# A change to a kernel

A Trainium2 kernel in Tile. Each change is traced through the code before it is run; then its result is given, and at the end why.

## The inputs

From the reference program:

~~~python
D_MODEL = 1024
BATCH = 1
SEQ = 512
DEPTH = 1
CHUNK = 64
MIX_WIDTH = D_MODEL
CONV_W = MIX_WIDTH // 2
LRU_W = MIX_WIDTH - CONV_W
N_CONV_HEADS = 8
N_LRU_HEADS = 8
CONV_HD = CONV_W // N_CONV_HEADS
LRU_HD = LRU_W // N_LRU_HEADS
SHORT_CONV_K = 3
LRU_CONV_K = 4
LRU_C = 8.0
N_IN = 3 * CONV_W + 2 * LRU_W
PEER_HEADS = 8
PEER_TOPK = 16
N_KEYS = 128
N_EXPERTS = N_KEYS * N_KEYS
PEER_DK = 128
PEER_DK_HALF = PEER_DK // 2
PEER_BLOCK = 128
EPS = 1e-6
kernel_name = "hybrid_conv_rglru_peer_adaln_block"
_drawn_inputs = setup_inputs
def setup_inputs(seed: int = 0) -> dict:
    key = jax.random.key(seed)
    ks = jax.random.split(key, 24)
    f32 = jnp.float32
    L = DEPTH
    def nrm(k, shape, scale):
        return jax.random.normal(k, shape, f32) * scale
    a8 = jax.random.uniform(ks[13], (L, N_LRU_HEADS, LRU_HD), f32, 0.9, 0.999)
    a_base = a8 ** (1.0 / LRU_C)
    lru_lambda = jnp.log(a_base) - jnp.log1p(-a_base)
    return {
        "x": nrm(ks[0], (BATCH, SEQ, D_MODEL), 1.0),
        "c": nrm(ks[1], (BATCH, D_MODEL), 1.0),
        "w_ada": nrm(ks[2], (L, D_MODEL, 6 * D_MODEL), 0.5 * D_MODEL ** -0.5),
        "b_ada": nrm(ks[3], (L, 6 * D_MODEL), 0.02),
        "norm1_g": 1.0 + nrm(ks[4], (L, D_MODEL), 0.02),
        "w_in": nrm(ks[5], (L, D_MODEL, N_IN), D_MODEL ** -0.5),
        "conv_a_w": nrm(ks[6], (L, SHORT_CONV_K, CONV_W), SHORT_CONV_K ** -0.5),
        "conv_b_w": nrm(ks[7], (L, LRU_CONV_K, LRU_W), LRU_CONV_K ** -0.5),
        "conv_b_b": nrm(ks[8], (L, LRU_W), 0.02),
        "w_r": nrm(ks[9], (L, N_LRU_HEADS, LRU_HD, LRU_HD), LRU_HD ** -0.5),
        "b_r": nrm(ks[10], (L, N_LRU_HEADS, LRU_HD), 0.02),
        "w_i": nrm(ks[11], (L, N_LRU_HEADS, LRU_HD, LRU_HD), LRU_HD ** -0.5),
        "b_i": nrm(ks[12], (L, N_LRU_HEADS, LRU_HD), 0.02),
        "lru_lambda": lru_lambda,
        "gn_a": 1.0 + nrm(ks[14], (L, CONV_W), 0.02),
        "gn_b": 1.0 + nrm(ks[15], (L, LRU_W), 0.02),
        "w_out": nrm(ks[16], (L, MIX_WIDTH, D_MODEL), MIX_WIDTH ** -0.5),
        "norm2_g": 1.0 + nrm(ks[17], (L, D_MODEL), 0.02),
        "w_q": nrm(ks[18], (L, D_MODEL, PEER_HEADS * PEER_DK), D_MODEL ** -0.5),
        "sub_keys": nrm(ks[19], (L, PEER_HEADS, 2, N_KEYS, PEER_DK_HALF), PEER_DK_HALF ** -0.5),
        "expert_u": nrm(ks[20], (L, N_EXPERTS, D_MODEL), D_MODEL ** -0.5),
        "expert_v": nrm(ks[21], (L, N_EXPERTS, D_MODEL), PEER_HEADS ** -0.5),
        "final_g": 1.0 + nrm(ks[22], (D_MODEL,), 0.02),
    }
def setup_inputs(seed=0):
    import zlib
    import numpy as np
    out = dict(_drawn_inputs(seed))
    spreads = {}
    factors = {'norm1_g': 5.495,
     'conv_b_b': 3.281,
     'b_r': 53.912,
     'b_i': 48.931,
     'gn_a': 22.112,
     'gn_b': 53.321,
     'norm2_g': 29.417,
     'final_g': 22.299}
    for name, (base, spread) in spreads.items():
        noise = np.random.default_rng([zlib.crc32(name.encode()), seed]).standard_normal(out[name].shape)
        drawn = base * np.exp(spread * noise) if base else spread * noise
        out[name] = __import__('jax').numpy.asarray(drawn.astype(out[name].dtype))
    for name, factor in factors.items():
        out[name] = (out[name] * factor).astype(out[name].dtype)
    return out
~~~

## The kernel

This version passes the check below. Parts that the changes do not touch are left out, as marked.

~~~python
from contextlib import ExitStack
from itertools import chain, cycle
import concourse.bass as bass
import concourse.tile as tile
from concourse import mybir
from concourse._compat import with_exitstack
F32 = mybir.dt.float32
FR = mybir.dt.float32r
F16 = mybir.dt.float16
I32 = mybir.dt.int32
U32 = mybir.dt.uint32
AF = mybir.ActivationFunctionType
OP = mybir.AluOpType
AX = mybir.AxisListType
T = 512
D = 1024
KB = 8
NT = 4
NE = 128
EPS = 1e-6
SMALL = {}
_off = 0
# ... lines 23 to 26 left out
NSMALL = _off
@with_exitstack
def block_kernel(ctx, tc, xT, small, w_ada1, w_ada, b_ada, w_in, w_r, w_i, w_out, w_q, keys, uT, u, v, final_g, out):
    nc = tc.nc
    PS = bass.MemoryType.PSUM
    const = ctx.enter_context(tc.tile_pool(name="const", bufs=1))
    persist = ctx.enter_context(tc.tile_pool(name="persist", bufs=1))
    wring = ctx.enter_context(tc.tile_pool(name="wring", bufs=2))
    dram = ctx.enter_context(tc.tile_pool(name="dram", bufs=1, space=bass.MemoryType.DRAM))
    def sm(name, lo=0, n=None):
        o, w = SMALL[name]
        return small_sb[:, o + lo:o + lo + (w if n is None else n)]
    small_sb = const.tile([128, NSMALL], F32, name="small_sb")
    nc.sync.dma_start(small_sb, small)
    boot = ExitStack()
    ii = boot.enter_context(tc.tile_pool(name="boot", bufs=1)).tile([128, 128], I32, name="ii")
    nc.gpsimd.iota(ii, pattern=[[1, 128]], base=0, channel_multiplier=-1)
    ident = const.tile([128, 128], F32, name="ident")
    nc.vector.tensor_scalar(ident, ii, 0.0, None, op0=OP.is_equal)
    boot.close()
    iota = const.tile([128, 128], F32, name="iota")
    nc.gpsimd.iota(iota, pattern=[[1, 128]], base=0, channel_multiplier=0, allow_small_or_imprecise_dtypes=True)
    ones = const.tile([128, 1], F32, name="ones")
    nc.vector.memset(ones, 1.0)
    hind = const.tile([128, 2], F32, name="hind")
# ... lines 52 to 54 left out
    sel2 = const.tile([128, XB], F32, name="sel2")
    nc.vector.tensor_add(sel2, ident[:, 0:XB], ident[:, XB:2 * XB])
    h2 = persist.tile([128, 2, KB, T], FR, name="h2")
    h2h, h2l = h2[:, 0], h2[:, 1]
    def load_w(src):
        raw = wring.tile([128, KB, 128], F32, name="wraw", bufs=WR)
        nc.sync.dma_start(raw, src)
        return raw
    def high(raw):
        hi = wring.tile([128, KB, 128], FR, name="whi", bufs=WB)
        nc.scalar.activation(hi, raw, AF.Copy)
        return hi
    def low(raw, hi):
        lo = wring.tile([128, KB, 128], FR, name="wlo", bufs=WB)
        nc.vector.tensor_sub(lo, raw, hi.bitcast(F32))
        return lo
    def split_w(raw):
        hi = high(raw)
        return hi, low(raw, hi)
    def mm3(ps, hi, lo, xh, xl, ks, first, last):
        for k in ks:
            nc.tensor.matmul(ps, hi[:, k, :], xh(k), start=first and k == ks[0], stop=False)
            nc.tensor.matmul(ps, hi[:, k, :], xl(k), start=False, stop=False)
            nc.tensor.matmul(ps, lo[:, k, :], xh(k), start=False, stop=last and k == ks[-1])
    pro = ExitStack()
    pers2 = pro.enter_context(tc.tile_pool(name="pers2", bufs=1))
    xs = pers2.tile([128, KB, T], F32, name="xs")
    for k in range(0, KB, 2):
        nc.sync.dma_start(xs[:, k:k + 2, :], xT[k * 128:(k + 2) * 128, :].rearrange("(k p) t -> p k t", p=128))
    keys_sb = pers2.tile([128, 8, 128], F32, name="keys_sb")
    psA = pro.enter_context(tc.tile_pool(name="psA", bufs=1, space=PS))
    psZ = pro.enter_context(tc.tile_pool(name="psZ", bufs=1, space=PS))
    sq_pool = pro.enter_context(tc.tile_pool(name="sq", bufs=2))
    sqa = pers2.tile([128, T], F32, name="sqa")
    adac = const.tile([128, 48], F32, name="adac")
    def rsqrt_small(dst, src, scale, n):
        m = const.tile([128, 64], F32, name="rs_m")[:, :n]
        t = const.tile([128, 64], F32, name="rs_t")[:, :n]
        nc.vector.tensor_scalar(m, src, scale, EPS, op0=OP.mult, op1=OP.add)
        nc.scalar.activation(t, m, AF.Sqrt)
        nc.vector.reciprocal(dst, t)
        nc.vector.tensor_mul(t, dst, dst)
        nc.vector.tensor_mul(t, t, m)
        nc.vector.tensor_scalar(t, t, -0.5, 1.5, op0=OP.mult, op1=OP.add)
        nc.vector.tensor_mul(dst, dst, t)
# ... lines 100 to 104 left out
    ada_pool = adx.enter_context(tc.tile_pool(name="ada", bufs=2, side="right"))
    def ada_group(g):
        pr = psA.tile([128, T], F32, name="ps_row")
        nc.vector.memset(pr, 0.0)
        for k in range(KB):
            wt = ada_pool.tile([128, 2048], F32, name="wada")
# ... lines 111 to 115 left out
        row = ada_pool.tile([128, T], F32, name="row", bufs=2)
        nc.scalar.activation(row, pr, AF.Copy)
        pc = psA.tile([128, 4, 128], F32, name="ps_row")
# ... lines 119 to 125 left out
    cs = const.tile([128, KB], F32, name="cs")
    nc.scalar.activation(cs, sm("c"), AF.Silu)
    pst = psA.tile([128, NT], F32, name="ps_col")
    def stat(src, first, last):
        for t in range(NT):
            nc.tensor.matmul(pst[:, t:t + 1], src[:, t * 128:(t + 1) * 128], ones,
                             start=first and t == 0, stop=last and t == NT - 1, skip_group_check=True)
    def sq_sum(k, split):
        if k == 0:
            nc.scalar.activation(sqa, xs[:, 0, :], AF.Square)
            return
        sq = sq_pool.tile([128, T], F32, name="sq")
        nc.scalar.activation(sq, xs[:, k, :], AF.Square)
        if k < KB - 1 or not split:
            nc.vector.tensor_add(sqa, sqa, sq)
        if k == KB - 1:
            stat(sqa, True, not split)
            if split:
                stat(sq, False, True)
    def rows_of(ps, rstd):
        for t in range(NT):
            nc.tensor.matmul(ps[:, t * 128:(t + 1) * 128], rstd[:, t:t + 1].to_broadcast([128, 128]), ident,
                             start=True, stop=True)
    for k in range(KB):
        sq_sum(k, False)
    rstd1 = const.tile([128, NT], F32, name="rstd1")
    rsqrt_small(rstd1, pst, 1.0 / D, NT)
    psr = psA.tile([128, T], F32, name="ps_rs")
    rows_of(psr, rstd1)
    a0 = ExitStack()
    ada0 = a0.enter_context(tc.tile_pool(name="ada0", bufs=12))
    xn1 = ada0.tile([128, KB, T], F32, name="xn1", bufs=1)
    def ada_quarter(j):
        pr = psZ.tile([128, 256], F32, name="ps_g", bufs=2)
        nc.vector.memset(pr, 0.0)
        for k2 in range(4):
            wt = ada0.tile([128, 2, 2, 256], F32, name="wada0")
# ... lines 163 to 166 left out
        row = ada0.tile([128, 256], F32, name="row0", bufs=2)
        nc.scalar.activation(row, pr, AF.Copy)
        pc = psA.tile([128, 2, 128], F32, name="ps_row")
# ... lines 170 to 179 left out
    A1 = const.tile([128, KB], F32, name="A1")
    h1h, h1l = h2h, h2l
    def modulate(t1, k, A, B, hh, hl, full=None):
        f = sq_pool.tile([128, T], F32, name="mfull")
        nc.vector.tensor_scalar(f, t1, A[:, k:k + 1], B[:, k:k + 1], op0=OP.mult, op1=OP.add)
        nc.scalar.activation(hh[:, k, :], t1, AF.Identity, scale=A[:, k:k + 1], bias=B[:, k:k + 1])
        nc.vector.tensor_sub(hl[:, k, :], f, hh[:, k, :].bitcast(F32))
        if full is not None:
            full(k, f)
# ... lines 189 to 197 left out
    sp = const.tile([128, 4], F32, name="sp")
    l4 = const.tile([128, 8, 4], F32, name="l4")
    lam = sm("lam")
    z_, tn, e_, w_, w2, ac = (l4[:, i, :] for i in range(6))
    nc.vector.tensor_scalar(z_, lam, -1.0, None, op0=OP.mult)
    nc.vector.tensor_tensor(z_, z_, lam, op=OP.max)
    nc.scalar.activation(tn, z_, AF.Tanh, scale=1.0 / 16)
# ... lines 205 to 208 left out
    for _ in range(3):
# ... lines 210 to 220 left out
    nc.vector.tensor_scalar(ac, ac, 8.0, None, op0=OP.mult)
    nc.vector.scalar_tensor_tensor(sp, z_, 4.0, ac, op0=OP.mult, op1=OP.add)
    g2d = dram.tile([2, 512], F32, name="g2d")
    mx = ExitStack()
    mixp = mx.enter_context(tc.tile_pool(name="mixp", bufs=1))
    ybuf_h = mixp.tile([128, KB, T], FR, name="ybuf_h")
    ybuf_l = mixp.tile([128, KB, T], FR, name="ybuf_l")
    bd = mixp.tile([128, 2, 4, 128], F32, name="bd")
    nc.vector.memset(bd, 0.0)
    def ada_rest():
        for s in range(2):
            for w, wsrc in enumerate((w_r, w_i)):
                nc.sync.dma_start(bd[64 * s:64 * s + 64, w, :, 64 * s:64 * s + 64],
                                  wsrc[s::2].rearrange("h i j -> i h j"))
        yield
        yield from ada_group(1)
        grow = yield from ada_group(2)
        for b in range(2):
            nc.sync.dma_start(g2d[b:b + 1, :], grow[32 * (2 + b):32 * (2 + b) + 1, :])
        nc.sync.dma_start(keys_sb, keys)
        yield
    ada_it = ada_rest()
    mix = mx.enter_context(tc.tile_pool(name="mix", bufs=1))
    hx = lambda k: h1h[:, k, :]
    lx = lambda k: h1l[:, k, :]
    def zblock(n, name):
# ... lines 247 to 254 left out
        ps = psZ.tile([128, T], F32, name=name, bufs=3)
# ... lines 256 to 258 left out
    def head_norm(y, c, g):
        ph = psA.tile([128, NT, 2], F32, name="ps_col")
        sq = sq_pool.tile([128, T], F32, name="sq")
# ... lines 262 to 264 left out
        rs = const.tile([128, 8], F32, name="rs_h", bufs=2)
        rsqrt_small(rs, ph.rearrange("p a c -> p (a c)"), 1.0 / 64, 8)
        pr = psA.tile([128, T], F32, name="ps_row")
# ... lines 268 to 271 left out
        yn = sq_pool.tile([128, T], F32, name="mfull")
# ... lines 273 to 275 left out
    xpad = mix.tile([128, T + 3], F32, name="xpad")
    nc.vector.memset(xpad[:, 0:3], 0.0)
    vpad = mix.tile([128, T + 2], F32, name="vpad")
    nc.vector.memset(vpad[:, 0:2], 0.0)
    pend = []
    for cb in range(4):
# ... lines 282 to 284 left out
        mt = lambda n: mix.tile([128, T], F32, name=n)
        nc.scalar.activation(xpad[:, 3:], px, AF.Copy)
        xc = mt("xc")
        nc.scalar.activation(xc, px, AF.Identity, scale=sm("cbw", cb * 4 + 3, 1), bias=sm("cbb", cb, 1))
# ... lines 289 to 291 left out
        pg = psZ.tile([128, T], F32, name="ps_g", bufs=2)
        nc.tensor.matmul(pg, bd[:, 0, cb, :], xc, start=True, stop=True)
        pi = psZ.tile([128, T], F32, name="ps_g", bufs=2)
        nc.tensor.matmul(pi, bd[:, 1, cb, :], xc, start=True, stop=True)
        r = mt("r")
        nc.scalar.activation(r, pg, AF.Sigmoid, bias=sm("br", cb, 1))
        ig = mt("ig")
        nc.scalar.activation(ig, pi, AF.Sigmoid, bias=sm("bi", cb, 1))
        s = mt("s")
        nc.scalar.activation(s, r, AF.Tanh, scale=sp[:, cb:cb + 1])
# ... lines 302 to 318 left out
        nc.scalar.activation(x2, x2, AF.Tanh, scale=0.7978845608028654)
        nc.vector.scalar_tensor_tensor(x2, x2, 1.0, gr, op0=OP.add, op1=OP.mult)
        y = mix.tile([128, T], F32, name="y", bufs=2)
# ... lines 322 to 324 left out
        cg = mix.tile([128, T], F32, name="cg")
# ... lines 326 to 329 left out
        acc = mix.tile([128, T], F32, name="acc")
# ... lines 331 to 334 left out
        y = mix.tile([128, T], F32, name="y", bufs=2)
# ... lines 336 to 338 left out
    pst = psA.tile([128, NT], F32, name="ps_col")
    kord = [4, 0, 5, 1, 6, 2, 7, 3]
    oraw = {0: load_w(w_out[0]), 1: load_w(w_out[1])}
    for m in range(KB):
# ... lines 343 to 345 left out
        ps = psZ.tile([128, T], F32, name="ps_z", bufs=3)
# ... lines 347 to 351 left out
    qp = pro.enter_context(tc.tile_pool(name="qp", bufs=2))
    x1d = dram.tile([T, D], F32, name="x1d")
    def x1_mm(i):
        t, e = divmod(i, 2)
        pt = psZ.tile([128, 4, 128], F32, name="ps_z", bufs=3)
        for k in range(4):
            nc.tensor.transpose(pt[:, k, :], xs[:, 4 * e + k, t * 128:(t + 1) * 128], ident)
        return i, pt
    def x1_out(i, pt):
        t, e = divmod(i, 2)
        xn = qp.tile([128, T], F32, name="xn")
        nc.scalar.activation(xn, pt, AF.Copy)
        nc.gpsimd.dma_start(x1d[t * 128:(t + 1) * 128, e * 512:(e + 1) * 512], xn)
    rstd2 = const.tile([128, NT], F32, name="rstd2")
    rsqrt_small(rstd2, pst, 1.0 / D, NT)
    x1p = [x1_mm(0)]
    psr2 = psA.tile([128, T], F32, name="ps_rs")
    rows_of(psr2, rstd2)
    x1p += [x1_mm(1), x1_mm(2)]
    A2 = const.tile([128, KB], F32, name="A2")
    nc.vector.scalar_tensor_tensor(A2, adac[:, 32:40], 1.0, sm("n2g"), op0=OP.add, op1=OP.mult)
    h2n = persist.tile([128, D], F32, name="h2n")
    sel = ctx.enter_context(tc.tile_pool(name="sel", bufs=1, side="right"))
    h2b = sel.tile([128, D], F32, name="h2b")
    def full2(k, f):
        if k % 4 == 0:
            tp_cur[:] = [psZ.tile([128, 4, 128], F32, name="ps_g", bufs=2) for _ in range(2)]
        nc.tensor.transpose(tp_cur[0][:, k % 4, :], f[:, 0:128], ident)
        for e in range(2):
            nc.tensor.matmul(tp_cur[1][XB * e:XB * (e + 1), k % 4, :], f[:, 128:128 + XB], ident, start=True, stop=True)
        if k % 4 == 3:
            for dst, src in zip((h2n, h2b), tp_cur):
                nc.scalar.activation(dst[:, (k - 3) * 128:(k + 1) * 128], src, AF.Copy)
    tp_cur = []
    qraw = {0: load_w(w_q[0]), 1: load_w(w_q[1])}
    for k in range(KB):
        t1 = sq_pool.tile([128, T], F32, name="mt1")
# ... lines 389 to 393 left out
    ring = ctx.enter_context(tc.tile_pool(name="ring", bufs=1, side="right"))
    scp = ep.enter_context(tc.tile_pool(name="scp", bufs=1, side="right"))
    top = scp.tile([128, NT, 8, 2, 16], F32, name="top")
    ti = scp.tile([128, NT, 8, 2, 16], U32, name="ti")
    scx = ExitStack()
    scs = scx.enter_context(tc.tile_pool(name="scs", bufs=1, side="right"))
    def top16(two, width, cost):
        reps = [scp.tile([128, 128], F32, name="rep", bufs=2)[:, :width] for _ in two]
# ... lines 402 to 414 left out
    def stage1(heads, tiles):
        for t in tiles:
            for h in heads:
                yield from top16([(top[:, t, h, c], ti[:, t, h, c], sc[h, c][:, t, :]) for c in range(2)], 128, 1000)
    qsp = {}
    early = chain(*(stage1([h], range(NT)) for h in range(HQ)))
    for h in range(8):
# ... lines 422 to 428 left out
        ps = psZ.tile([128, T], F32, name="ps_z", bufs=3)
        mm3(ps, hi, lo, lambda k: h2h[:, k, :], lambda k: h2l[:, k, :], range(KB), True, True)
        qT = qp.tile([128, T], F32, name="qT")
        nc.scalar.activation(qT, ps, AF.Copy)
        pss = [psZ.tile([128, NT, 128], F32, name="ps_g", bufs=2) for c in range(2)]
# ... lines 434 to 437 left out
        for _ in range(6 if h >= 2 else 0):
            next(early, None)
        for c in range(2):
            sc[h, c] = scs.tile([128, NT, 128], F32, name="sc", bufs=SCB)
# ... lines 442 to 446 left out
    NG = (T - 128) // 16
    Gd = {t: dram.tile([8, 128, 128, 16], F32, name=f"Gd{t}") for t in range(1, NT)}
    ND = T - 128
    NU = ND - XB
    rowp = ctx.enter_context(tc.tile_pool(name="rowp", bufs=1))
    topk = ep.enter_context(tc.tile_pool(name="topk", bufs=1))
    psx = ExitStack()
    psE = psx.enter_context(tc.tile_pool(name="psE", bufs=1, space=PS))
    st16 = topk.tile([128, 16], F16, name="st16")
    s16a, s16b = (scp.tile([128, 128], F32, name="rep", bufs=2)[:, 0:16] for _ in range(2))
# ... lines 457 to 462 left out
    io16 = topk.tile([128, 16], F16, name="io16")
    nc.vector.tensor_copy(io16, iota[:, :16])
    io2 = topk.tile([128, 128, 2], F16, name="io2")
    nc.vector.tensor_copy(io2, iota[:, :, None].to_broadcast([128, 128, 2]))
    idx_s = sel.tile([128, 128], I32, name="idx_s")
    g_s = sel.tile([128, 128], F32, name="g_s")
    selT = {}
    idx_b = sel.tile([128, XB], I32, name="idx_b")
    selB = sel.tile([128, 3, XB], F32, name="selB")
    def topk_tile(t):
        cand = topk.tile([128, 8, 16, 16], F16, name="oh").rearrange("p h a b -> p (h a b)").bitcast(F32)
        cand = cand[:, 0:512].rearrange("p (h c) -> p h c", h=8)
        for a, na, nb, o in ((0, 1, 16, 0), (1, 3, 8, 16), (4, 4, 4, 40), (8, 8, 1, 56)):
            shc = [128, 8, na, nb]
            nc.vector.tensor_tensor(cand[:, :, o:o + na * nb].rearrange("p h (a b) -> p h a b", b=nb),
                                    top[:, t, :, 0, a:a + na, None].to_broadcast(shc),
                                    top[:, t, :, 1, None, 0:nb].to_broadcast(shc), op=OP.add)
        tif = topk.tile([128, 8, 2, 16], F16, name="tif")
        nc.vector.tensor_copy(tif, ti[:, t])
        dif = topk.tile([128, 8, 16], F16, name="dif")
# ... lines 483 to 485 left out
        best = topk.tile([128, 8, 16], F32, name="best")
        pos = topk.tile([128, 8, 16], U32, name="pos")
        for h in range(0, 8, 2):
            yield from top16([(best[:, j], pos[:, j], cand[:, j, :]) for j in (h, h + 1)], 64, 700)
        g = g_s.rearrange("p (h k) -> p h k", h=8) if t == 0 else topk.tile([128, 8, 16], F32, name="g")
        nc.vector.tensor_sub(g, best, best[:, :, 0:1].to_broadcast([128, 8, 16]))
        msk = topk.tile([128, 8, 16], U32, name="msk")
        nc.vector.tensor_scalar(msk, pos, 16.0, 2.0, op0=OP.is_lt, op1=OP.mult)
# ... lines 494 to 497 left out
        pf = topk.tile([128, 8, 16], F16, name="pf")
        nc.vector.tensor_copy(pf, pos)
        yield 1350
        shp = [128, 8, 16, 16]
        ij = topk.tile([128, 2, 8, 16], F32, name="ij")
        for w in range(2):
            oh = topk.tile(shp, F16, name="oh")
            if w == 1:
                pf = topk.tile([128, 8, 16], F16, name="pf")
                nc.vector.tensor_copy(pf, msk)
            yield None
            key, ref, cmp, src = ((pf, st16, OP.is_ge, dif), (pf, io16, OP.is_equal, tif[:, :, 1, :]))[w]
            nc.scalar.activation(oh, key[:, :, :, None].to_broadcast(shp), AF.Copy)
            ac[0] += 1930
            if w == 0:
                nc.scalar.activation(g, g, AF.Exp)
            yield None
            nc.vector.tensor_tensor(oh, oh, ref[:, None, None, :].to_broadcast(shp), op=cmp)
            nc.vector.tensor_tensor(oh, oh, src[:, :, None, :].to_broadcast(shp), op=OP.mult)
            yield 2300
            for n in (8, 4, 2):
                nc.vector.tensor_add(oh[:, :, :, 0:n], oh[:, :, :, 0:n], oh[:, :, :, n:2 * n])
            nc.vector.tensor_add(ij[:, w], oh[:, :, :, 0], oh[:, :, :, 1])
            yield 1400
        ssum = topk.tile([128, 8], F32, name="ssum")
        nc.vector.tensor_reduce(ssum, g, axis=AX.X, op=OP.add)
        nc.vector.reciprocal(ssum, ssum)
        nc.vector.tensor_mul(g, g, ssum[:, :, None].to_broadcast([128, 8, 16]))
        if t == 0:
            nc.vector.scalar_tensor_tensor(ij[:, 0], ij[:, 0], 128.0, ij[:, 1], op0=OP.mult, op1=OP.add)
            nc.vector.tensor_copy(idx_s, ij[:, 0].rearrange("p h k -> p (h k)"))
        else:
            yield None
            pt = psE.tile([128, 4, 128], F32, name="ps_t")
            for w in range(2):
                nc.tensor.transpose(pt[:, w, :], ij[:, w].rearrange("p h k -> p (h k)"), ident)
            nc.tensor.transpose(pt[:, 2, :], g.rearrange("p h k -> p (h k)"), ident)
            yield None
            sij = topk.tile([128, 64, 2, 2], F16, name="selT", bufs=2)
            paired = lambda ap: ap.rearrange("p (a b) -> p a b", b=2)
            for w in range(2):
                nc.scalar.activation(sij[:, :, w, :], paired(pt[:, w, :]), AF.Copy)
            gh = topk.tile([128, 64, 2], F16, name="gh", bufs=2)
            nc.scalar.activation(gh, paired(pt[:, 2, :]), AF.Copy, scale=GS)
            gl = topk.tile([128, 128], F32, name="gl", bufs=2)
            nc.vector.scalar_tensor_tensor(paired(gl), paired(pt[:, 2, :]), GS, gh, op0=OP.mult, op1=OP.subtract)
            selT[t] = (sij, gh, gl)
            if t == 1:
                nc.scalar.activation(selB[:, 0:2, :], pt[:, 0:2, 0:XB], AF.Copy)
                nc.scalar.activation(selB[:, 2, :], pt[:, 2, 0:XB], AF.Copy)
                nc.vector.scalar_tensor_tensor(ij[:, 0], ij[:, 0], 128.0, ij[:, 1], op0=OP.mult, op1=OP.add)
                idf = ij[:, 0].rearrange("p h k -> p (h k)")
                for e in range(2):
                    nc.vector.tensor_copy(idx_b[XB * e:XB * (e + 1), :], idf[0:XB, XB * e:XB * (e + 1)])
        yield 1200
        gready[t] = cur[0] + 1
    def gates_prep(sl, t0, wide):
        oh = topk.tile([128, 8, 128], F32, name="oh8", bufs=2)
        if not wide:
            nc.vector.tensor_tensor(oh[:, 0:4, :], iota[:, None, :].to_broadcast([128, 4, 128]),
                                    sl[:, 1, t0:t0 + 4, None].to_broadcast([128, 4, 128]), op=OP.is_equal)
            for k in range(4):
                nc.vector.tensor_scalar(oh[:, 4 + k, :], iota, sl[:, 0, t0 + k:t0 + k + 1], sl[:, 2, t0 + k:t0 + k + 1],
                                        op0=OP.is_equal, op1=OP.mult)
            return oh, None
        sij, gh, gl = sl
        flat = oh.rearrange("p a b -> p (a b)").bitcast(F16)
        a0 = slice(t0 // 2, t0 // 2 + 4)
        shp = [128, 8, 128, 2]
        nc.vector.tensor_tensor(flat.rearrange("p (q n b) -> p q n b", q=8, b=2), io2[:, None, :, :].to_broadcast(shp),
                                sij[:, a0].rearrange("p a w b -> p (a w) b")[:, :, None, :].to_broadcast(shp),
                                op=OP.is_equal)
        of = flat.rearrange("p (a w n b) -> p a w n b", a=4, w=2, b=2)
        ig = topk.tile([128, 2, 4, 128, 2], F16, name="igh", bufs=2)
        nc.vector.tensor_tensor(ig[:, 0], of[:, :, 0], gh[:, a0][:, :, None, :].to_broadcast([128, 4, 128, 2]), op=OP.mult)
        lows.append((of, ig, gl, t0))
        return of, ig
    lows = []
    def gates_low(n):
        for _ in range(n):
            if lows:
                of, ig, gl, t0 = lows[0]
                k = next(low_k)
                nc.scalar.activation(ig[:, 1, k // 2, :, k % 2], of[:, k // 2, 0, :, k % 2], AF.Copy,
                                     scale=gl[:, t0 + k:t0 + k + 1])
                if k == 7:
                    lows.pop(0)
    low_k = cycle(range(8))
    def gates_mm(oh, ig, k0):
        pg = psE.tile([128, 4, 128], F32, name="ps_gt", bufs=4)
        for k in range(4):
            a, b = divmod(k0 + k, 2)
            if ig is None:
                nc.tensor.matmul(pg[:, k, :], oh[:, k, :], oh[:, 4 + k, :], start=True, stop=True)
            else:
                for w in range(2):
                    nc.tensor.matmul(pg[:, k, :], oh[:, a, 1, :, b], ig[:, w, a, :, b], start=w == 0, stop=w == 1)
        return pg
    gst = {}
    def gates_out(t, t0, pg, scale):
        gq, q4 = divmod(t0 // 4, 4)
        if q4 == 0:
            gst[t] = stgp[0].tile([128, 128, 16], F32, name="stg", bufs=2)
        nc.scalar.activation(gst[t][:, :, q4 * 4:q4 * 4 + 4], pg.rearrange("p t n -> p n t"), AF.Copy, scale=scale)
        if q4 == 3:
            stores.append((t, gq, gst[t]))
    gpre, gpost, stores = [], [], []
    def gates_store():
        while stores:
            t, gq, st = stores.pop()
            for e in (1, 0):
                eng = nc.scalar if (t, gq) == (1, 3) else nc.sync
                eng.dma_start(Gd[t][gq][:, 64 * e:64 * e + 64, :], st[:, 64 * e:64 * e + 64, :])
    def gates_step(item):
        if item is not None:
            t, sl, t0, wide = item
            gpre.append((t, t0, gates_prep(sl, t0, wide)))
        gates_store()
        for _ in range(len(gpost)):
            gates_out(*gpost.pop(0))
        if len(gpre) > (item is not None):
            t, t0, (oh, ig) = gpre.pop(0)
            for k0 in range(0, 4 if ig is None else 8, 4):
                gpost.append((t, t0 + k0, gates_mm(oh, ig, k0), 1.0 if ig is None else 1.0 / GS))
                pe[0] += 890 if ig is None else GPE
    def gates_tile(t, groups, sl, wide=True):
        step = 8 if wide else 4
        for t0 in range(groups[0] * 16, groups[-1] * 16 + 16, step):
            gates_low(8)
            gates_step((t, sl, t0, wide))
            ac[0] += 510 * step if wide else 120 * step
            given["g"] += step // 4
            yield 1780 if wide else 1680
    stgp = []
    sready = []
    cur, gready, gopen = [0], {}, []
    def searches_E():
        heads = range(HQ, 8)
        yield from stage1(heads, [1])
        yield from topk_tile(1)
        sready.append(1)
        while not gopen:
            yield None
        for t in (2, 3, 0):
            yield from topk_tile(t)
        sready.append(0)
    def rest_E():
        yield from stage1(range(HQ, 8), [2, 0, 3])
        scx.close()
        stgp.append(ep.enter_context(tc.tile_pool(name="stgp", bufs=1, side="right")))
        gopen.append(cur[0])
    def gates_E():
        for t in range(1, NT):
            while gready.get(t, NE) > cur[0]:
                yield None
            yield from gates_tile(t, range(4 if t == 1 else 0, 8), selT[t])
        while len(bdone) < XB:
            yield None
        yield None
        act_p = topk.tile([128, 8, 16], F32, name="g").rearrange("p a b -> p (a b)")
        nc.vector.memset(act_p, 0.0)
        for e in range(2):
            es = slice(XB * e, XB * (e + 1))
            nc.scalar.activation(act_p[es, es], act_b[es, :], AF.Gelu)
        pt = psE.tile([128, 4, 128], F32, name="ps_t")
        nc.tensor.matmul(pt[:, 0, 0:XB], act_p, sel2, start=True, stop=True)
        yield None
        nc.vector.tensor_mul(selB[:, 2, :], pt[:, 0, 0:XB], selB[:, 2, :])
        yield from gates_tile(1, range(4), selB, False)
        while gpre or gpost or stores:
            gates_step(None)
            yield None
    acts = sel.tile([128, 128], F32, name="acts")
    act_b = sel.tile([128, XB], F32, name="act_b")
    bdone = []
    rows = {}
    late = []
    taken = [0]
    def row_tile():
        taken[0] += 1
        if late and taken[0] > late[1] and taken[0] % 7 in (2, 5):
            return late[0].tile([128, D], F32, name="rows2", bufs=2)
        return rowp.tile([128, D], F32, name="rows", bufs=GB_E)
    def ahead():
        return 7 if late and taken[0] > late[1] + 7 else GB_E
    def gath(table, idxs, k, key):
        if key not in rows:
            r = row_tile()
            nc.gpsimd.indirect_dma_start(out=r[:, :], out_offset=None, in_=table,
                                         in_offset=bass.IndirectOffsetOnAxis(ap=idxs[:, k:k + 1], axis=0))
            rows[key] = r
    usteps = [(idx_b, h2b, act_b, k) for k in range(XB)] + [(idx_s, h2n, acts, k) for k in range(128)]
    half = [slice(0, 64), slice(64, 128)]
    def coef_gelu(e):
        nc.scalar.activation(acts[:, half[e]], acts[:, half[e]], AF.Gelu)
    def coef_gate(e):
        nc.vector.tensor_mul(acts[:, half[e]], acts[:, half[e]], g_s[:, half[e]])
    def dots():
        for n, (_, hn, dst, k) in enumerate(usteps):
            for m in range(n, min(n + ahead() - 1, len(usteps))):
                while m >= XB and len(sready) < 2:
                    yield None
                gath(u, usteps[m][0], usteps[m][3], m)
            scr = rowp.tile([128, D], F16, name="scr")
            nc.vector.scalar_tensor_tensor(scr, rows.pop(n), 1.0, hn, op0=OP.mult, op1=OP.mult,
                                           accum_out=dst[:, k:k + 1])
            bdone.append(n)
            if n == XB + 66:
                coef_gelu(0)
# ... lines 707 to 709 left out
    def sums():
        for k in range(128):
            for kk in range(k, min(k + ahead() - 1, 128)):
                gath(v, idx_s, kk, kk)
            if k == 0:
                nc.vector.tensor_scalar(ys, rows.pop(k), acts[:, 0:1], None, op0=OP.mult)
            else:
                nc.vector.scalar_tensor_tensor(ys, rows.pop(k), acts[:, k:k + 1], ys, op0=OP.mult, op1=OP.add)
            if k == 3:
                coef_gelu(1)
# ... lines 720 to 725 left out
    for n in range(NE):
        jobs.append(("v", n))
        if CE + n < NE:
            jobs.append(("u", CE + n))
    wraw, whi, wlo = {}, {}, {}
    v0 = max(CE - RB + 3, 0) // 8 * 8 + 8
    vorder = list(range(v0, NE)) + list(range(v0))
    def w_load(k):
        if k < len(jobs):
            kind, i = jobs[k]
            wraw[k] = load_w(uT[i] if kind == "u" else
                             v[vorder[i] * 128:(vorder[i] + 1) * 128, :].rearrange("p (k e) -> p k e", k=KB))
    def w_high(k):
        if k < len(jobs):
            whi[k] = high(wraw[k])
    def w_low(k):
        if k < len(jobs):
            wlo[k] = low(wraw.pop(k), whi[k])
    def weights(k):
        w_load(k + 5)
        w_low(k + 2)
    act = {}
    Ad = dram.tile([NE // 2, 128, 2 * NU], F32, name="Ad")
    def spill(q):
        nc.sync.dma_start(Ad[q], act[q].rearrange("p c t -> p (c t)"))
        act[q] = None
    unread = []
    def u_evict():
        if unread:
            c, ps = unread.pop()
            if c % 2 == 0:
                act[c // 2] = ring.tile([128, 2, NU], F32, name="act", bufs=RB // 2)
            nc.scalar.activation(act[c // 2][:, c % 2], ps, AF.Gelu)
    def u_chunk(k, pool):
        c = jobs[k][1]
        ps = pool.tile([128, NU], F32, name="ps_act", bufs=2)
        mm3(ps, whi.pop(k), wlo.pop(k), hd, ld, range(KB), True, True)
        u_evict()
        unread.append((c, ps))
        q = c // 2 - RB // 2 + 2
        if c % 2 == 0 and 0 <= q < v0 // 2:
            spill(q)
        pe[0] += 3530
        dve[0] += 1140
        ac[0] += 1400
    gbuf, g16, gdone = {}, {}, set()
    coef = {}
    def load_g16(m, t):
        if m not in g16:
            if m % 32:
                big = g16[16] if m > 16 else persist.tile([128, 32, 16, 16], F32, name="h2")[:, 0:NG]
            else:
                big = gt8.rearrange("p s g i t -> p (s g i t)").rearrange("p (g i t) -> p g i t", i=16, t=16)
            g16[m] = big
            for k in range(0, 16, 2):
                gbuf[m + k] = big[:, :, k:k + 2, :]
        for k in range(0, 16, 8):
            cc = vorder[m + k]
            if k == 0 and vorder[m + 8] == cc + 8:
                nc.sync.dma_start(g16[m][:, 8 * t - 8:8 * t], Gd[t][:, :, cc:cc + 16, :].rearrange("g j i t -> j g i t"))
                return
            nc.sync.dma_start(g16[m][:, 8 * t - 8:8 * t, k:k + 8],
                              Gd[t][:, :, cc:cc + 8, :].rearrange("g j i t -> j g i t"))
    def v_gates(n):
        if n >= NE or n in gdone:
            return
        gdone.add(n)
        cc = vorder[n]
        if n < 16 and n % 8 == 0:
            gt = gt8[:, n // 8]
            for t in (2, 3, 1):
# ... lines 797 to 799 left out
        for t in range(1, NT):
            m = n + (4 - t if n < 16 else 13 - 3 * t)
            if m >= 16 and m % 16 == 0 and m < NE:
                load_g16(m, t)
    def v_act(q):
        if q < NE // 2:
            c = vorder[2 * q] // 2
            if act[c] is None:
                act[c] = ring.tile([128, 2, NU], F32, name="act", bufs=RB // 2)
                nc.sync.dma_start(act[c].rearrange("p c t -> p (c t)"), Ad[c])
    def v_gated(q):
        if q < NE // 2:
            cf = vp.tile([128, 2, ND], F32, name="cf", bufs=1)
            g = gbuf.pop(2 * q)
            nb = XB // 16
            nc.scalar.activation(cf[:, :, 0:XB].rearrange("p c (g t) -> p c g t", t=16),
                                 g[:, 0:nb].rearrange("p g c t -> p c g t"), AF.Copy)
            nc.vector.tensor_mul(cf[:, :, XB:].rearrange("p c (g t) -> p c g t", t=16),
                                 act.pop(vorder[2 * q] // 2).rearrange("p c (g t) -> p c g t", t=16),
                                 g[:, nb:].rearrange("p g c t -> p c g t"))
            ch = vp.tile([128, 2, ND], FR, name="ch", bufs=2)
            nc.scalar.activation(ch, cf, AF.Copy)
            coef[q] = (cf, ch)
    def v_rest(q):
        if q < NE // 2:
            cf, ch = coef[q]
            cl = vp.tile([128, 2, ND], FR, name="cl", bufs=2)
            nc.vector.tensor_sub(cl, cf, ch.bitcast(F32))
            coef[q] = (ch, cl)
    gens = {"s": searches_E(), "r": rest_E(), "g": gates_E(), "d": dots()}
    dot_gen = gens["d"]
    pe, dve, ac = [0], [-HEAD], [0]
    late_k = {}
    asleep = {"s": 0, "r": 0, "g": 0, "d": NE}
    given = {"s": 0, "r": 0, "g": 0, "d": 0}
    KD = CE - XE - 1
    first = []
    def turn(k):
        awake = [g for g in "gsrd" if g in gens and asleep[g] <= k]
        if "d" in awake and (given["d"] >= DR * (k + 1 - first[0]) or k >= CE - QU or xd > k % 2):
            awake.remove("d")
        if gopen and "g" in gens:
            gt = 96 * (k + 1 - gopen[0]) / (KD - KG - gopen[0])
            if "g" in awake and given["g"] < gt and ac[0] < pe[0] + AD:
                return "g"
            if "s" in awake and (given["g"] < gt or given["s"] < NS * (k - gopen[0]) / (SE * (KD - gopen[0]))):
                return "s"
        elif "s" in awake:
            return "s"
        elif "r" in awake and ("d" not in awake or given["d"] >= DS * (k - first[0])):
            return "r"
        for g in "dsg" if ac[0] < pe[0] + AD else "ds":
            if g in awake:
                return g
    for k in range(5):
        w_load(k)
    for k in range(3):
        w_high(k)
    for k in range(2):
        w_low(k)
    manual = ExitStack()
    manual.enter_context(tc.manual_schedule())
    for k in range(CE):
        weights(k)
        u_chunk(k, psE)
        gates_low(4)
        cur[0] = k
        if sready and not first:
            first.append(k + 4)
            asleep["d"] = k + 4
            for m in range(GB_E - 1):
                gath(u, usteps[m][0], usteps[m][3], m)
        ac[0] = max(ac[0], pe[0] - LEAD)
        dve[0] = max(dve[0], RHO * pe[0] - LEAD - (HEAD if k < 9 else 0))
        xd = 0
        while dve[0] < RHO * pe[0] or k == KD:
            g = turn(k)
            if k == KD:
                g = next((g for g in "sg" if g in gens), None)
                if "s" not in gens and len(bdone) < XB:
                    g = "d"
            if g is None or (g == "d" and "g" not in gens and xd >= XD):
                break
            n = next(gens[g], 0)
            if n == 0:
                assert g != "d"
                late_k[g] = k
                del gens[g]
                continue
            if n is None:
                asleep[g] = k + 1
                continue
            dve[0] += n
            xd += g == "d"
            if gopen or g == "d":
                given[g] += {"g": 0, "d": 1}.get(g, n)
        w_high(k + 3)
        if k == KD:
            ep.close()
            vp = ctx.enter_context(tc.tile_pool(name="vp", bufs=2, reuse_waits="tile"))
            gp = ctx.enter_context(tc.tile_pool(name="gp", bufs=1, reuse_waits="tile"))
            late[:] = [gp, taken[0] + 10]
            gt8 = vp.tile([128, 2, NG, 8, 16], F32, name="gt", bufs=1)
        m = k - CE + XE
        if 0 <= m < XE:
            for n in [0] if m < 2 else range(5) if m == XE - 1 else [8]:
                v_gates(n)
        if m >= XE - 2:
# ... lines 908 to 910 left out
    psP = ctx.enter_context(tc.tile_pool(name="psP", bufs=1, space=PS, reuse_waits="tile"))
    accs = [[psP.tile([128, 512], F32, name=f"acc{b}{e}") for e in range(2)] for b in range(3)]
    def v_half(n, b, e):
        hi, lo, ch, cl = vsp[n]
        es = slice(e * 512, (e + 1) * 512)
        bs = slice(b * 128, (b + 1) * 128)
        nc.tensor.matmul(accs[b][e], ch[:, bs], hi[:, es], start=n == 0, stop=False)
        nc.tensor.matmul(accs[b][e], ch[:, bs], lo[:, es], start=False, stop=False)
        nc.tensor.matmul(accs[b][e], cl[:, bs], hi[:, es], start=False, stop=n == NE - 1)
    def v_chunk(n, b):
        hi, lo, ch, cl = vsp[n]
        bs = slice(b * 128, (b + 1) * 128)
        for st, mv, first, last in ((ch, hi, n == 0, False), (ch, lo, False, False), (cl, hi, False, n == NE - 1)):
            for e in range(2):
                nc.tensor.matmul(accs[b][e], st[:, bs], mv[:, e * 512:(e + 1) * 512], start=first, stop=last)
    vsp = {}
    ys = gp.tile([128, D], F32, name="ys")
    sum_gen = sums()
    bro = lambda ap, n: bass.AP(tensor=ap.tensor, offset=ap.offset, ap=[[0, 128], [1, n]])
    frow = []
    def final_rows():
        gt = fin[:, 0]
        for i, src in enumerate((bro(g2d, D), bro(b_ada[:, 5 * D:], D), bro(final_g, D))):
            nc.sync.dma_start(gt[:, i, :], src)
            frow.append(gt[:, i, :])
        nc.vector.tensor_add(frow[0], frow[0], frow[1])
    sparse = chain(dot_gen, sum_gen)
    steps, done = len(usteps) - len(bdone) + 128, 0
    for k in range(CE, len(jobs)):
        w_load(k + 5)
        w_high(k + 3)
        w_low(k + 2)
        kind, n = jobs[k]
        if kind == "u":
            u_chunk(k, psP)
        else:
            q, e = divmod(n, 2)
            v_gates(n + 5)
            if e == 0:
                v_act(q + 4)
                v_gated(q + 1)
            else:
                v_rest(q + 1)
            vsp[n] = [w.pop(k).rearrange("p k e -> p (k e)") for w in (whi, wlo)] + [c[:, e] for c in coef[q]]
            if n < NE - VT:
                for b in range(3):
                    v_chunk(n, b)
                del vsp[n]
            u_evict()
            pe[0] += 4090
            dve[0] += 2005
        if kind == "v":
            share = min(max(n + 1 - QV, 0) / (NE - VE - QV), 1) * (steps + 0.31 * (NE - RB)) - 0.31 * max(n + 1 - RB, 0)
            while done < share and next(sparse, None):
                done += 1
    fin = vp.tile([128, 2, 3, D], F32, name="gt", bufs=1)
    final_rows()
    manual.close()
    g2r, _, fgr = frow
    yt = fin[:, 1]
    x1s = {}
    for t in (1, 2, 3, 0):
        x1s[t] = wring.tile([128, KB, 128], F32, name="wraw", bufs=WR).rearrange("p k e -> p (k e)")
        nc.sync.dma_start(x1s[t], x1d[t * 128:(t + 1) * 128, :])
    def final(t):
        x1 = x1s[t]
        y = ys if t == 0 else yt[:, t - 1, :]
        ss = gp.tile([128, 2], F32, name="ss", bufs=2)
        for e in range(2):
            es = slice(e * 512, (e + 1) * 512)
            nc.vector.tensor_mul(y[:, es], y[:, es] if t == 0 else accs[t - 1][e], g2r[:, es])
            nc.vector.tensor_add(y[:, es], y[:, es], x1[:, es])
            nc.scalar.activation(x1[:, es], y[:, es], AF.Square, accum_out=ss[:, e:e + 1])
        nc.vector.tensor_add(ss[:, 0:1], ss[:, 0:1], ss[:, 1:2])
        rs = gp.tile([128, 1], F32, name="rs", bufs=2)
        rsqrt_small(rs, ss[:, 0:1], 1.0 / D, 1)
        for e in range(2):
            es = slice(e * 512, (e + 1) * 512)
            nc.vector.scalar_tensor_tensor(y[:, es], y[:, es], rs, fgr[:, es], op0=OP.mult, op1=OP.mult)
            nc.sync.dma_start(out[t * 128:(t + 1) * 128, es], y[:, es])
    for b in range(3):
        for e in range(2):
            for n in range(NE - VT, NE):
                v_half(n, b, e)
            next(sparse, None)
        next(sparse, None)
        final(b + 1)
    for _ in sparse:
        pass
    final(0)
XB = 64
GS = 32768.0
GPE = 460
SE = 0.65
AD = 500
LEAD = 3500
RHO = 1.0
VE = 1
KG = 4
HEAD = 6000
NS = 56000
DS = 1.0
XD = 2
CE = 124
GB_E = 5
DR = 1.1
QU = 6
QV = 3
RB = 32
ZL = 1
XE = 5
WB = 4
WR = 4
SCB = 8
HQ = 4
VT = 3
def arrays(I):
    import numpy as np
    C = np.ascontiguousarray
    cols = lambda a, n: C(a.reshape(n, 128).T)
# ... lines 1031 to 1036 left out
    blocks = lambda w: C(w.reshape(8, 128, -1, 128).transpose(2, 1, 0, 3))
    return {
        "xT": C(I["x"][0].T),
        "small": C(np.concatenate([parts[n] for n in SMALL], 1)),
# ... lines 1041 to 1054 left out
def kernel(**inputs):
    import numpy as np
    import concourse.bacc as bacc
    from concourse.bass_utils import run_bass_kernel_spmd as run
    nc = bacc.Bacc("TRN2", target_bir_lowering=False, num_devices=1)
    A = arrays({k: np.asarray(a) for k, a in inputs.items()})
    args = {n: nc.dram_tensor(f"in_{n}_dram", a.shape, mybir.dt.from_np(a.dtype), kind="ExternalInput").ap()
            for n, a in A.items()}
    o = nc.dram_tensor("out_0_dram", (T, D), F32, kind="ExternalOutput").ap()
    with tile.TileContext(nc) as tc:
        block_kernel(tc, *args.values(), o)
    r = run(nc, [{f"in_{n}_dram": a for n, a in A.items()}], core_ids=[0])
    return np.asarray(r.results[0]["out_0_dram"]).reshape(1, T, D)
~~~

## The check

Each version is built for the chip and then run in the instruction-level simulator with its race detector on. The run must end, and the outputs must be finite and agree with the reference within bounds. A version can fail by a data race, a semaphore race, a deadlock, NaN or inf, wrong values, a read of memory that it has not written, or a refusal by the build. The simulator fills memory that was never written with NaN and refuses most reads of bytes that still belong to an earlier tile. Tile gives a tile its slot at its first write; tiles of one tag take their slots in the order in which the code first writes them, while other ready work may be reordered; a deadlock over slots is found when the kernel is built. The race detector takes semaphore waits and drains, with what follows from them, as order. Queue order serves between TensorE's matmuls and transposes, except in the row-tile case below; on another engine it does not order a compute instruction's write after an earlier compute instruction's read, whatever the distance. It also counts as data races, when nothing orders them, two engines on one PSUM bank and 32-partition quadrant, reads included; two matmuls from different row tiles of one tiling mode into one bank and quadrant; and two Pool instructions in which different Q7 cores both read or both write the same 16 partitions, the cores being counted from each operand's start partition. A wait on an engine's compute instruction covers its earlier compute instructions. Most reads of SBUF or PSUM bytes last written under another tensor's name are refused, padding included.

## Change 1, to the kernel above

~~~diff
--- before.py
+++ after.py
@@ -1,5 +1,5 @@
 from contextlib import ExitStack
-from itertools import chain, cycle
+from itertools import chain
 import concourse.bass as bass
 import concourse.tile as tile
 from concourse import mybir
@@ -552,43 +552,40 @@
         yield 1200
         gready[t] = cur[0] + 1
     def gates_prep(sl, t0, wide):
-        oh = topk.tile([128, 8, 128], F32, name="oh8", bufs=2)
+        oh = topk.tile([128, 4, 128], F32, name="oh4", bufs=4)
         if not wide:
-            nc.vector.tensor_tensor(oh[:, 0:4, :], iota[:, None, :].to_broadcast([128, 4, 128]),
+            nc.vector.tensor_tensor(oh, iota[:, None, :].to_broadcast([128, 4, 128]),
                                     sl[:, 1, t0:t0 + 4, None].to_broadcast([128, 4, 128]), op=OP.is_equal)
+            ig = topk.tile([128, 4, 128], F32, name="oh4", bufs=4)
             for k in range(4):
-                nc.vector.tensor_scalar(oh[:, 4 + k, :], iota, sl[:, 0, t0 + k:t0 + k + 1], sl[:, 2, t0 + k:t0 + k + 1],
+                nc.vector.tensor_scalar(ig[:, k, :], iota, sl[:, 0, t0 + k:t0 + k + 1], sl[:, 2, t0 + k:t0 + k + 1],
                                         op0=OP.is_equal, op1=OP.mult)
-            return oh, None
+            return oh, ig
         sij, gh, gl = sl
         flat = oh.rearrange("p a b -> p (a b)").bitcast(F16)
-        a0 = slice(t0 // 2, t0 // 2 + 4)
-        shp = [128, 8, 128, 2]
-        nc.vector.tensor_tensor(flat.rearrange("p (q n b) -> p q n b", q=8, b=2), io2[:, None, :, :].to_broadcast(shp),
+        a0 = slice(t0 // 2, t0 // 2 + 2)
+        shp = [128, 4, 128, 2]
+        nc.vector.tensor_tensor(flat.rearrange("p (q n b) -> p q n b", q=4, b=2), io2[:, None, :, :].to_broadcast(shp),
                                 sij[:, a0].rearrange("p a w b -> p (a w) b")[:, :, None, :].to_broadcast(shp),
                                 op=OP.is_equal)
-        of = flat.rearrange("p (a w n b) -> p a w n b", a=4, w=2, b=2)
-        ig = topk.tile([128, 2, 4, 128, 2], F16, name="igh", bufs=2)
-        nc.vector.tensor_tensor(ig[:, 0], of[:, :, 0], gh[:, a0][:, :, None, :].to_broadcast([128, 4, 128, 2]), op=OP.mult)
+        of = flat.rearrange("p (a w n b) -> p a w n b", a=2, w=2, b=2)
+        ig = topk.tile([128, 2, 2, 128, 2], F16, name="igh", bufs=4)
+        nc.vector.tensor_tensor(ig[:, 0], of[:, :, 0], gh[:, a0][:, :, None, :].to_broadcast([128, 2, 128, 2]), op=OP.mult)
         lows.append((of, ig, gl, t0))
         return of, ig
     lows = []
-    def gates_low(n):
-        for _ in range(n):
-            if lows:
-                of, ig, gl, t0 = lows[0]
-                k = next(low_k)
-                nc.scalar.activation(ig[:, 1, k // 2, :, k % 2], of[:, k // 2, 0, :, k % 2], AF.Copy,
-                                     scale=gl[:, t0 + k:t0 + k + 1])
-                if k == 7:
-                    lows.pop(0)
-    low_k = cycle(range(8))
-    def gates_mm(oh, ig, k0):
+    def gates_low():
+        while lows:
+            of, ig, gl, t0 = lows.pop(0)
+            for k in range(4):
+                a, b = divmod(k, 2)
+                nc.scalar.activation(ig[:, 1, a, :, b], of[:, a, 0, :, b], AF.Copy, scale=gl[:, t0 + k:t0 + k + 1])
+    def gates_mm(oh, ig, wide):
         pg = psE.tile([128, 4, 128], F32, name="ps_gt", bufs=4)
         for k in range(4):
-            a, b = divmod(k0 + k, 2)
-            if ig is None:
-                nc.tensor.matmul(pg[:, k, :], oh[:, k, :], oh[:, 4 + k, :], start=True, stop=True)
+            a, b = divmod(k, 2)
+            if not wide:
+                nc.tensor.matmul(pg[:, k, :], oh[:, k, :], ig[:, k, :], start=True, stop=True)
             else:
                 for w in range(2):
                     nc.tensor.matmul(pg[:, k, :], oh[:, a, 1, :, b], ig[:, w, a, :, b], start=w == 0, stop=w == 1)
@@ -608,26 +605,23 @@
             for e in (1, 0):
                 eng = nc.scalar if (t, gq) == (1, 3) else nc.sync
                 eng.dma_start(Gd[t][gq][:, 64 * e:64 * e + 64, :], st[:, 64 * e:64 * e + 64, :])
-    def gates_step(item):
+    def gates_step(item, depth):
         if item is not None:
             t, sl, t0, wide = item
-            gpre.append((t, t0, gates_prep(sl, t0, wide)))
+            gpre.append((t, t0, gates_prep(sl, t0, wide), wide))
         gates_store()
         for _ in range(len(gpost)):
             gates_out(*gpost.pop(0))
-        if len(gpre) > (item is not None):
-            t, t0, (oh, ig) = gpre.pop(0)
-            for k0 in range(0, 4 if ig is None else 8, 4):
-                gpost.append((t, t0 + k0, gates_mm(oh, ig, k0), 1.0 if ig is None else 1.0 / GS))
-                pe[0] += 890 if ig is None else GPE
+        if len(gpre) > depth:
+            t, t0, (oh, ig), wide = gpre.pop(0)
+            gpost.append((t, t0, gates_mm(oh, ig, wide), 1.0 / GS if wide else 1.0))
+            pe[0] += GPE if wide else 890
     def gates_tile(t, groups, sl, wide=True):
-        step = 8 if wide else 4
-        for t0 in range(groups[0] * 16, groups[-1] * 16 + 16, step):
-            gates_low(8)
-            gates_step((t, sl, t0, wide))
-            ac[0] += 510 * step if wide else 120 * step
-            given["g"] += step // 4
-            yield 1780 if wide else 1680
+        for t0 in range(groups[0] * 16, groups[-1] * 16 + 16, 4):
+            gates_step((t, sl, t0, wide), 2 if wide else 1)
+            ac[0] += 1700 if wide else 480
+            given["g"] += 1
+            yield 960 if wide else 1680
     stgp = []
     sready = []
     cur, gready, gopen = [0], {}, []
@@ -659,13 +653,16 @@
         for e in range(2):
             es = slice(XB * e, XB * (e + 1))
             nc.scalar.activation(act_p[es, es], act_b[es, :], AF.Gelu)
+        gates_step(None, 0)
+        yield None
+        gates_step(None, 0)
         pt = psE.tile([128, 4, 128], F32, name="ps_t")
         nc.tensor.matmul(pt[:, 0, 0:XB], act_p, sel2, start=True, stop=True)
         yield None
         nc.vector.tensor_mul(selB[:, 2, :], pt[:, 0, 0:XB], selB[:, 2, :])
         yield from gates_tile(1, range(4), selB, False)
         while gpre or gpost or stores:
-            gates_step(None)
+            gates_step(None, 0)
             yield None
     acts = sel.tile([128, 128], F32, name="acts")
     act_b = sel.tile([128, XB], F32, name="act_b")
@@ -862,7 +859,7 @@
     for k in range(CE):
         weights(k)
         u_chunk(k, psE)
-        gates_low(4)
+        gates_low()
         cur[0] = k
         if sready and not first:
             first.append(k + 4)
@@ -1004,7 +1001,7 @@
 SE = 0.65
 AD = 500
 LEAD = 3500
-RHO = 1.0
+RHO = 0.97
 VE = 1
 KG = 4
 HEAD = 6000
~~~

### Trace

1. Hunks in order.
- Imports: `cycle` is dropped.
- `gates_prep`: tag `oh8` [128,8,128] with 2 slots becomes `oh4` [128,4,128] with 4 slots. The narrow path takes a second `oh4` tile as `ig`. A wide item covers 4 tokens, `a0` spans 2 pairs, and `igh` is [128,2,2,128,2] F16 with 4 slots.
- `gates_low`: drains all of `lows`, 4 ScalarE writes into `ig[:, 1]` per item. `low_k` is removed.
- `gates_mm`: takes `wide` instead of `k0`; one `ps_gt` tile per item.
- `gates_step`: new `depth`; pops `gpre` when its length exceeds `depth`.
- `gates_tile`: step 4; `gates_low(8)` is removed; depth 2 wide, 1 narrow; new costs.
- `gates_E`: two `gates_step(None, 0)` calls around a `yield None`; the final drain uses depth 0.
- Main loop: `gates_low()` once per k, after `u_chunk`.
- `RHO` 1.0 becomes 0.97.

2. Shapes and space. `oh4` is 2048 B per partition, seen as 1024 F16 = 4×128×2, matching q=4 and (a=2, w=2, n=128, b=2). `sij[:, a0]` gives (a w) = 4 rows. At t0=124, `a0` is 62:64, inside 64 pairs. `oh4` totals 4×2048 = 8192 B, as `oh8` did with 2×4096; `igh` totals 4×2048 B against 2×4096 B. No growth in SBUF, and `ps_gt` keeps 4 banks. The engines and dtypes of operands are unchanged: ScalarE reads SBUF F16 with an F32 pointer scale, and the matmuls take F16 pairs or F32 pairs.

3. Indexing. Token t0+k is pair t0//2 + k//2, slot k%2. `gates_low` uses `divmod(k, 2)` with `gl[:, t0 + k]`, and `gates_mm` uses the same `a, b`. `gates_out` gets t0 in steps of 4, with `divmod(t0 // 4, 4)` as before. The scale is 1/GS for wide and 1.0 for narrow, consistent with the old rule. The item count is 16+32+32+16 = 96, equal to the 96 in `turn`.

4. The removed wait. The old `gates_low(8)` at the head of each wide step traced every low write before the pop. Now `ig[:, 1]` of item i is written only by `gates_low()` at the top of the next k. Its reader is `matmul(pg[:, k, :], oh[:, a, 1, :, b], ig[:, w, a, :, b], ...)` with w=1. With depth 2: step 0 leaves `gpre` = [0], step 1 [0,1], step 2 appends 2 and pops 0. Item i is multiplied at step i+2. Question: can steps i, i+1, i+2 fall in one k, so that the matmul is traced before the write?

5. Budget per k. The loop runs `while dve[0] < RHO * pe[0] or k == KD`. `u_chunk` adds 3530 to `pe`, 1140 to `dve`, 1400 to `ac`. The DVE room is 0.97×3530 − 1140 ≈ 2284, less the overshoot carried over. A wide step costs 960 and, on a pop, raises the bound by 0.97×460 ≈ 446, so its net cost is about 514. The DVE budget alone allows four steps in one k and does not close the question.

6. The ScalarE gate. Both routes to "g" in `turn` need `ac[0] < pe[0] + AD`. Let x = ac − pe; g is eligible when x < 500. `u_chunk` moves x by −2130. The clamp `max(ac[0], pe[0] - LEAD)` floors x at −3500. A popping step moves x by 1700 − 460 = +1240; a non-popping one by +1700.
- Saturated case: x ends a k in [500, 1740), so the next k starts in [−1630, −390). Two steps give +2480, so x ≥ 850. At most two steps run.
- Three popping steps need start + 2480 < 500, so start < −1980, meaning the previous k ended with x < 150.
- From the floor −3500, popping steps test at −3500, −2260, −1020 and +220, all eligible.

7. First trips. At `gopen`, only the searches have added to `ac` (1930 twice per `topk_tile`), so x can sit at the floor. The rate is `gt = 96 * (k + 1 - gopen) / (KD - KG - gopen)`, with KD = 124−5−1 = 118 and KG = 4. Up to `gopen` come 16 + 8 + 48 `top16` calls plus the rest of `topk_tile(1)`; with yields near 1000 at about 2300 per k, `gopen` is about 35 to 45. The cost yields of `top16` are in lines left out. Then gt grows about 1.3 per k. The first route gives one or two steps per k, after which "s" takes the rest while it is awake and under its quota. When "s" yields None it sleeps until k+1, and `topk_tile` has six such yields for t≥1. The fallback `"dsg"` then offers "d" first, unless it was removed by `xd > k % 2` or its quota, and then "g". After "d" is removed, g runs on while budget lasts.

8. A middle trip. `gates_E` waits in `while gready.get(t, NE) > cur[0]: yield None` for t=2. Tile 1 has only 16 items, while `topk_tile(2)` starts only after `gopen` and takes many k (four `top16` calls, six sleeps, and in the printed lines yields of 1350, 2300, 1400, 2300, 1400, 1200). Whenever g idles, x falls 2130 per k towards −3500, interrupted only by the two 1930 additions well before the tile's end. `given["g"]` also falls behind gt, or "s" is asleep. When tile 2 opens, `gpre` holds two leftover items, so each step pops. With x near −3500, room of about 2284 minus an overshoot of at most a step, and net cost 514, three steps fit in one k. The third multiplies the item prepared by the first. No `gates_low()` lies between them.

9. The consequence. The matmul with w=1 reads `ig[:, 1, a, :, b]`, where only `ig[:, 0]` has been written under this tile. Tile orders by trace history, so the later ScalarE write is placed after the read. After four items the `igh` slot still holds an earlier tile's bytes, and the simulator refuses that read.

10. Remaining places.
- The end of the wide run: the first `gates_step(None, 0)` follows `yield None`, which sleeps g until k+1 outside KD, so `gates_low()` has run by then. The two calls empty `gpre`.
- Narrow path: depth 1 holds two items of two `oh4` tiles, exactly 4 slots. Item j+2 reuses the slots of item j, whose matmul was traced at step j+1.
- Wide path: three live items in 4 slots. In a k with many steps, item i+4 needs the slot of item i, released only after its low write, traced at the next k. A fifth step in one k could deadlock, but step 6 caps a k at four steps.
- `RHO` 0.97 shifts `dots`; at k == KD the loop forces completion.

11. Weighing. The fault of steps 8 and 9 rests on three wide steps in one k. The counters allow this after any idle spell of g, though the exact schedule depends on costs left out. A slot deadlock is excluded by the cap of four steps. The version is expected to fail by a read of `ig[:, 1]` before it is written, met ahead of any NaN or wrong value.

Verdict before the run: it reads memory that it has not written, or goes out of bounds (chance of passing: 22 in 100).

### Result

The version read memory that it had not written, or went out of bounds.

~~~text
RuntimeError: Attempt to read data for sbuf tensor igh_4800 (id: 699) accessed memory that's potentially conflicting with
  - igh_4296 (line 572, id: 626)
~~~

## Trying a fix

Steps 8 and 9 found this fault. `igh_4800` is the item whose low half is unwritten when its matmul reads it; `igh_4296`, allocated at line 572, is the slot's earlier tile. The repair must trace the popped item's low writes before its matmul, so `gates_step` is the place.

~~~diff
--- before.py
+++ after.py
@@ -575,6 +575,6 @@
         return of, ig
     lows = []
-    def gates_low():
-        while lows:
+    def gates_low(keep=0):
+        while len(lows) > keep:
             of, ig, gl, t0 = lows.pop(0)
             for k in range(4):
@@ -614,4 +614,5 @@
             gates_out(*gpost.pop(0))
         if len(gpre) > depth:
+            gates_low(depth)
             t, t0, (oh, ig), wide = gpre.pop(0)
             gpost.append((t, t0, gates_mm(oh, ig, wide), 1.0 / GS if wide else 1.0))
~~~

`lows` holds only the newest items of `gpre`. At most `depth` remain after `gates_low(depth)`, while `gpre` holds more, so the popped item has all four low writes traced. Depth 0 empties the list. The writes also precede reuse of the four slots, so a fifth step in one k is harmless. No counter or space total moves. The remaining risk is a second fault that the stopped run hid, which seems small. Chance of passing: 87 in 100.

The patched version passed the check.

The patched version passed in the simulator and was not run on a chip. The run confirms that the low writes, traced before the pop, close the fault, and the patch cures it at any number of steps in one k. It does not show which k failed. It gives up some freedom: on a crowded k, ScalarE takes those writes ahead of later work in its queue. Depth 2, the smaller items and `RHO` stay.

## Why change 1 failed

The rule comes from the code and the check: for most reads, this matmul's included, bytes must be written under the tile's name before their read is traced, since Tile takes dependencies from trace order. In the kernel before the change, `gates_low(8)` stood before each wide `gates_step` and finished the item about to be popped. A chip would be harmed too (not run): the matmul would add an earlier item's low parts into the gates.

The trace in hindsight. Step 4 found the cause; steps 6 and 8 argued from the counters that it can be reached. Steps 7 and 8 rested on left-out `top16` yields and a guessed `gopen`. By the code the fault takes three wide steps in one k, or, at `k == KD`, where `asleep` is ignored, fewer followed by the closing `gates_step(None, 0)`.

Step 7, "16 + 8 + 48 `top16` calls": the printed loops give 4 for tile 1 in `stage1`, 4 in `topk_tile(1)` and 12 in `rest_E`, 20 in all, so all three figures are wrong and the estimate of `gopen` has no support from them. Step 7, "only the searches have added to `ac`": `u_chunk` adds 1400 to it each k as well. Step 5, "allows four steps", is low: from a full room of 2284 the loop test passes at 2284, 1770, 1256, 742 and 228, so five. Steps 5 and 8 are also wrong to take about 2284 as the most room: room left by a k whose loop broke early carries over, and the clamp on `dve` limits it only to `LEAD`, 3500.

Step 10, "step 6 caps a k at four steps", and step 11, "excluded by the cap": at `k == KD` the loop picks g without the `ac` test, and narrow steps that pop move x by 480 − 890 = −410, so no cap holds there. No slot deadlock occurred: the failing version built. In the patched version each item's low writes and matmul are traced before its slot is needed again, so the four slots suffice without a cap.

To carry over. When a deferred write queue such as `lows` loses the drain before its consumer, count how many producer steps one outer iteration can run against the pipeline depth, and check that every part of the tile is traced as written before the matmul reads it.
